# A change to a kernel

A Trainium2 kernel in Tile for eight cores. Each change is traced through the code before it is run; then its result is given, and at the end why.

## The inputs

From the reference program:

~~~python
D_MODEL = 1024
BATCH = 1
SEQ = 2048
DEPTH = 1
SSM_WIDTH = D_MODEL // 2
SSM_GROUP = 16
SSM_GROUPS = SSM_WIDTH // SSM_GROUP
SSM_STATE = 64
ATTN_HEADS = 8
ATTN_HEAD_DIM = 64
ATTN_WIDTH = ATTN_HEADS * ATTN_HEAD_DIM
Q_BLOCK = 128
LN_EPS = 1e-5
DEEPNORM_ALPHA = (2.0 * DEPTH) ** 0.25
DEEPNORM_BETA = (8.0 * DEPTH) ** -0.25
IN_SPLITS = (SSM_WIDTH, SSM_WIDTH, ATTN_WIDTH, ATTN_WIDTH, ATTN_WIDTH, ATTN_HEADS,
             ATTN_WIDTH, D_MODEL, D_MODEL)
IN_COLS = sum(IN_SPLITS)
kernel_name = "hybrid_s5_fox_gated_deepnorm"
~~~

The reference program's inputs, by name, type and shape, before any split over the cores:

~~~text
x: bfloat16 [1, 2048, 1024]
c: bfloat16 [1, 1024]
w_ada: bfloat16 [1, 1024, 3072]
b_ada: bfloat16 [1, 3072]
w_in: bfloat16 [1, 1024, 5128]
b_f: bfloat16 [1, 8]
lam_re: bfloat16 [1, 32, 64]
lam_im: bfloat16 [1, 32, 64]
log_dt: bfloat16 [1, 32]
ssm_b_re: bfloat16 [1, 32, 64, 16]
ssm_b_im: bfloat16 [1, 32, 64, 16]
ssm_c_re: bfloat16 [1, 32, 16, 64]
ssm_c_im: bfloat16 [1, 32, 16, 64]
ssm_d: bfloat16 [1, 512]
w_glu: bfloat16 [1, 512, 1024]
w_proj_ssm: bfloat16 [1, 512, 1024]
w_proj_attn: bfloat16 [1, 512, 1024]
w_out: bfloat16 [1, 1024, 1024]
ln_g: bfloat16 [1, 1024]
ln_b: bfloat16 [1, 1024]
~~~

## The kernel

This version passes the check below.

~~~python
import math
from contextlib import ExitStack
from concourse import bass, mybir
from concourse.masks import make_identity
F32 = mybir.dt.float32
BF = mybir.dt.bfloat16
ACT = mybir.ActivationFunctionType
OP = mybir.AluOpType
AX = mybir.AxisListType
S8 = ("core_a", "core_b", "hbm")
ALPHA = 2.0 ** 0.25
LN_EPS = 1e-5
MAGIC = 12582912.0
NEG = -1.0e30
GROUPS = [list(range(8))]
TWO_PI = 2 * math.pi * (1 - 2e-7)
def input_shard_spec():
    return {
        "w_ada": (None, None, S8),
        "b_ada": (None, S8),
        "lam_re": (None, S8, None),
        "lam_im": (None, S8, None),
        "log_dt": (None, S8),
        "ssm_b_re": (None, S8, None, None),
        "ssm_b_im": (None, S8, None, None),
        "ssm_c_re": (None, S8, None, None),
        "ssm_c_im": (None, S8, None, None),
        "ssm_d": (None, S8),
    }
def kernel(tc, ins, outs):
    nc = tc.nc
    st = ExitStack()
    with st:
        st.enter_context(nc.allow_non_contiguous_dma("small parameter loads"))
        st.enter_context(nc.allow_low_precision("bf16 compute"))
        st.enter_context(tc.manual_schedule())
        _body(tc, nc, ins, outs[0], st)
def _body(tc, nc, ins, out, st):
    V, A, G, T, SP = nc.vector, nc.scalar, nc.gpsimd, nc.tensor, nc.sync
    cst = st.enter_context(tc.sbuf_pool(name="cst", bufs=1))
    big = st.enter_context(tc.sbuf_pool(name="big", bufs=1))
    tmp = st.enter_context(tc.sbuf_pool(name="tmp", bufs=2))
    psm = st.enter_context(tc.psum_pool(name="psm", bufs=3))
    psx = st.enter_context(tc.psum_pool(name="psx", bufs=2))
    pss = st.enter_context(tc.psum_pool(name="pss", bufs=2))
    pso = st.enter_context(tc.psum_pool(name="pso", bufs=1))
    SZ = {F32: 4, BF: 2}
    cur = [0]
    place = {}
    def bt(name, shape, dt, at=None):
        n = SZ[dt]
        for d in shape[1:]:
            n *= d
        n = (n + 31) // 32 * 32
        if at is None:
            off = cur[0]
            cur[0] += n
        else:
            off = place[at[0]] + at[1]
        place[name] = off
        return big.tile(list(shape), dt, name=name, offset=off)
    def mm(shape=(128, 512), dt=F32):
        return psm.tile(list(shape), dt, name="mm", tag="mm")
    def ct(name, shape, dt=F32):
        return cst.tile(list(shape), dt, name=name)
    def sync_dep(later, earlier):
        tc.add_manual_dep(later.ins, earlier.ins.name,
                          mybir.DependencyInfo(mybir.DependencyClass.Sync, mybir.DependencyReason.DATA), reason="pace")
    modr = bt("modr", [16, 384], F32)
    qkr = bt("qkr", [128, 2, 8, 256], BF)
    vr = bt("vr", [128, 8, 132], BF)
    xdr = bt("xdr", [64, 8, 2, 256], BF)
    yr = bt("yr", [64, 8, 2, 256], BF)
    orv = [bt("orv0", [64, 8, 128], BF), bt("orv1", [64, 8, 128], BF)]
    x_sb = bt("x_sb", [128, 2, 1024], BF)
    wada = bt("wada", [128, 8, 384], BF)
    wqk = bt("wqk", [128, 8, 1024], BF)
    wxs0 = bt("wxs0", [128, 8, 512], BF)
    wvf = bt("wvf", [128, 8, 520], BF)
    wzs = bt("wzs", [128, 8, 512], BF)
    wza = bt("wza", [128, 8, 512], BF)
    wg = bt("wg", [128, 8, 2048], BF)
    zs = bt("zs", [128, 4, 256], BF)
    za = bt("za", [64, 8, 256], BF)
    gt = bt("gt", [128, 16, 256], BF)
    place["dead"] = cur[0]
    cur[0] += 8224
    qks = bt("qks", [64, 2, 8, 256], BF)
    shared = [modr[:], qkr[0:64], vr[:], xdr[:], yr[:], orv[0][:]]
    ccx = tc.collective(replica_groups=GROUPS, shared_outs=shared, sems=6)
    cc = ccx.__enter__()
    s_mod, s_qk, s_v, s_x, s_y, s_o = cc.sems
    cT = ct("cT", [128, 8], BF)
    SP.dma_start(out=cT[:], in_=ins["c"][0, :].rearrange("(p k) -> p k", k=8))
    wada_v = ins["w_ada"][0, :, :].rearrange("(p k) n -> p k n", k=8)
    A.dma_start(out=wada[:], in_=wada_v)
    onesb = ct("onesb", [128, 128], BF)
    V.memset(onesb[:], 1.0)
    warm = ct("warm", [1, 2])
    V.memset(warm[:], 0.0)
    A.activation(warm[:], warm[:], ACT.Tanh)
    lr = ct("lr", [128, 4], BF)
    li = ct("li", [128, 4], BF)
    ldt = ct("ldt", [128, 4], BF)
    G.dma_start(out=ldt[:], in_=ins["log_dt"][0, :].partition_broadcast(128))
    for h in range(2):
        G.dma_start(out=lr[h * 64:(h + 1) * 64, :], in_=ins["lam_re"][0, :, :].rearrange("g n -> n g"))
        G.dma_start(out=li[h * 64:(h + 1) * 64, :], in_=ins["lam_im"][0, :, :].rearrange("g n -> n g"))
    pid = nc.sync.partition_id()
    for b in range(2):
        SP.dma_start(out=x_sb[:, b, :], in_=ins["x"][0, bass.ds(pid * 128 + b * 1024, 128), :])
    bada = ct("bada", [1, 384], BF)
    SP.dma_start(out=bada[:], in_=ins["b_ada"][:, :])
    win = ins["w_in"][0].rearrange("(k p) n -> p k n", p=128)
    B1 = ct("B1", [128, 4, 16], BF)
    B2 = ct("B2", [128, 4, 16], BF)
    cnat = ct("cnat", [64, 2, 64], BF)
    d16 = ct("d16", [16, 4], BF)
    def param_loads():
        G.dma_start(out=B1[0:64], in_=ins["ssm_b_re"][0].rearrange("g n h -> n g h"))
        G.dma_start(out=B1[64:128], in_=ins["ssm_b_im"][0].rearrange("g n h -> n g h"))
        G.dma_start(out=B2[0:64], in_=ins["ssm_b_im"][0].rearrange("g n h -> n g h"))
        G.dma_start(out=B2[64:128], in_=ins["ssm_b_re"][0].rearrange("g n h -> n g h"))
        G.dma_start(out=cnat[:, 0, :], in_=ins["ssm_c_re"][0].rearrange("g h n -> (g h) n"))
        G.dma_start(out=cnat[:, 1, :], in_=ins["ssm_c_im"][0].rearrange("g h n -> (g h) n"))
        G.dma_start(out=d16[:], in_=ins["ssm_d"][0, :].rearrange("(g h) -> h g", g=4))
    def paced(o, i):
        d = SP.dma_start(out=o, in_=i)
        sync_dep(d, wl[-2])
        wl.append(d)
    identf = ct("identf", [128, 128])
    make_identity(nc, identf[:])
    ident = ct("ident", [128, 128], BF)
    G.tensor_copy(ident[:], identf[:])
    onesf = ct("onesf", [128, 128])
    V.memset(onesf[:], 1.0)
    sel8 = ct("sel8", [16, 8])
    G.affine_select(out=sel8[:], in_=onesf[0:16, 0:8], pattern=[[-2, 8]], compare_op=OP.is_ge, fill=0.0, base=0, channel_multiplier=1)
    G.affine_select(out=sel8[:], in_=sel8[:], pattern=[[2, 8]], compare_op=OP.is_ge, fill=0.0, base=1, channel_multiplier=-1)
    mhalf = ct("mhalf", [128, 2])
    V.memset(mhalf[:], -0.5)
    one0 = ct("one0", [1, 2], BF)
    V.memset(one0[:], 0.0)
    V.memset(one0[:, 0:1], 1.0)
    zb = ct("zb", [1, 272], BF)
    V.memset(zb[:], 0.0)
    qa = qkr[:, 0].rearrange("p r (b f) -> p b r f", b=2)
    ka = qkr[:, 1].rearrange("p r (b f) -> p b r f", b=2)
    kio = ct("kio", [128, 9])
    G.iota(kio[:], pattern=[[1, 9]], base=0, channel_multiplier=0, allow_small_or_imprecise_dtypes=True)
    cio = ct("cio", [128, 257])
    G.iota(cio[:], pattern=[[1, 257]], base=0, channel_multiplier=0, allow_small_or_imprecise_dtypes=True)
    V.memset(qkr[64:128], 0.0)
    def dummies(n):
        dmy = pso.tile([128, 260], F32, name="po", tag="po")
        for _ in range(n):
            T.matmul(dmy[:, 0:128], lhsT=onesb[:], rhs=onesb[:], start=True, stop=True)
    dummies(44)
    cf = ct("cf", [128, 8])
    A.activation(cf[:], cT[:], ACT.Tanh, scale=0.5)
    V.scalar_tensor_tensor(out=cf[:], in0=cf[:], scalar=1.0, in1=cT[:], op0=OP.add, op1=OP.mult)
    V.tensor_scalar(out=cf[:], in0=cf[:], scalar1=0.5, scalar2=None, op0=OP.mult)
    chl = ct("chl", [128, 8, 2], BF)
    V.tensor_copy(chl[:, :, 0], cf[:])
    V.tensor_tensor(out=chl[:, :, 1], in0=cf[:], in1=chl[:, :, 0], op=OP.subtract)
    tb = {}
    def frac(t, r):
        V.tensor_scalar(out=r, in0=t, scalar1=MAGIC, scalar2=MAGIC, op0=OP.add, op1=OP.subtract)
        V.tensor_tensor(out=t, in0=t, in1=r, op=OP.subtract)
    def tables():
        dt_ = ct("dt_", [128, 4])
        A.activation(dt_[:], ldt[:], ACT.Exp)
        a_ = ct("a_", [128, 4])
        V.tensor_tensor(out=a_[:], in0=lr[:], in1=dt_[:], op=OP.mult)
        tn = ct("tn", [128, 4])
        A.activation(tn[:], a_[:], ACT.Tanh, scale=0.5)
        f1 = ct("f1", [128, 4])
        rnd = ct("rnd", [128, 4, 9])
        ph = ct("ph", [128, 4, 9])
        V.scalar_tensor_tensor(out=f1[:], in0=li[:], scalar=1.0 / (2 * math.pi), in1=dt_[:], op0=OP.mult, op1=OP.mult)
        frac(f1[:], rnd[:, :, 0])
        V.tensor_tensor(out=ph[:], in0=f1[:].unsqueeze(2).to_broadcast([128, 4, 9]),
                        in1=kio[:].unsqueeze(1).to_broadcast([128, 4, 9]), op=OP.mult)
        frac(ph[:], rnd[:])
        yield
        em1 = ct("em1", [128, 4])
        V.tensor_scalar(out=em1[:], in0=tn[:], scalar1=-1.0, scalar2=1.0, op0=OP.mult, op1=OP.add)
        V.reciprocal(em1[:], em1[:])
        V.scalar_tensor_tensor(out=em1[:], in0=tn[:], scalar=2.0, in1=em1[:], op0=OP.mult, op1=OP.mult)
        cs = ct("cs", [128, 4, 9])
        V.tensor_scalar(out=cs[:], in0=ph[:], scalar1=0.25, scalar2=None, op0=OP.add)
        frac(cs[:], rnd[:])
        sinT = bt("sinT", [128, 4, 257], F32)
        cosT = bt("cosT", [128, 4, 257], F32)
        rT = bt("rT", [128, 4, 257], F32, at=("dead", 0))
        for g in range(4):
            V.tensor_scalar(out=sinT[:, g, :], in0=cio[:], scalar1=ph[:, g, 8:9], scalar2=None, op0=OP.mult)
        yield
        frac(sinT[:], rT[:])
        yield
        V.tensor_scalar(out=cosT[:], in0=sinT[:], scalar1=0.25, scalar2=None, op0=OP.add)
        frac(cosT[:], rT[:])
        yield
        shf = ct("shf", [128, 4])
        A.activation(shf[:], f1[:], ACT.Sin, scale=TWO_PI / 2)
        sn = ct("sn", [128, 4, 9])
        A.activation(sn[:], ph[:], ACT.Sin, scale=TWO_PI)
        A.activation(cs[:], cs[:], ACT.Sin, scale=TWO_PI)
        A.activation(sinT[:], sinT[:], ACT.Sin, scale=TWO_PI)
        A.activation(cosT[:], cosT[:], ACT.Sin, scale=TWO_PI)
        mg = ct("mg", [128, 4, 9])
        V.memset(mg[:, :, 0], 1.0)
        V.tensor_scalar(out=mg[:, :, 1], in0=em1[:], scalar1=1.0, scalar2=None, op0=OP.add)
        V.tensor_tensor(out=mg[:, :, 2], in0=mg[:, :, 1], in1=mg[:, :, 1], op=OP.mult)
        V.tensor_tensor(out=mg[:, :, 3:5], in0=mg[:, :, 1:3], in1=mg[:, :, 2:3].to_broadcast([128, 4, 2]), op=OP.mult)
        V.tensor_tensor(out=mg[:, :, 5:9], in0=mg[:, :, 1:5], in1=mg[:, :, 4:5].to_broadcast([128, 4, 4]), op=OP.mult)
        den = ct("den", [128, 4])
        t4 = ct("t4", [128, 4])
        V.tensor_tensor(out=den[:], in0=lr[:], in1=lr[:], op=OP.mult)
        V.tensor_tensor(out=t4[:], in0=li[:], in1=li[:], op=OP.mult)
        V.tensor_tensor(out=den[:], in0=den[:], in1=t4[:], op=OP.add)
        V.reciprocal(den[:], den[:])
        yield
        Pr = ct("Pr", [128, 4, 9])
        Pi = ct("Pi", [128, 4, 9])
        V.tensor_tensor(out=Pr[:], in0=mg[:], in1=cs[:], op=OP.mult)
        V.tensor_tensor(out=Pi[:], in0=mg[:], in1=sn[:], op=OP.mult)
        am1 = ct("am1", [128, 4])
        V.tensor_tensor(out=am1[:], in0=em1[:], in1=cs[:, :, 1], op=OP.mult)
        V.scalar_tensor_tensor(out=t4[:], in0=shf[:], scalar=-2.0, in1=shf[:], op0=OP.mult, op1=OP.mult)
        V.tensor_tensor(out=am1[:], in0=am1[:], in1=t4[:], op=OP.add)
        cr = ct("cr", [128, 4])
        ci = ct("ci", [128, 4])
        V.tensor_tensor(out=cr[:], in0=am1[:], in1=lr[:], op=OP.mult)
        V.tensor_tensor(out=t4[:], in0=Pi[:, :, 1], in1=li[:], op=OP.mult)
        V.tensor_tensor(out=cr[:], in0=cr[:], in1=t4[:], op=OP.add)
        V.tensor_tensor(out=cr[:], in0=cr[:], in1=den[:], op=OP.mult)
        V.tensor_tensor(out=ci[:], in0=Pi[:, :, 1], in1=lr[:], op=OP.mult)
        V.tensor_tensor(out=t4[:], in0=am1[:], in1=li[:], op=OP.mult)
        V.tensor_tensor(out=ci[:], in0=ci[:], in1=t4[:], op=OP.subtract)
        V.tensor_tensor(out=ci[:], in0=ci[:], in1=den[:], op=OP.mult)
        yield
        V.tensor_scalar(out=B2[0:64], in0=B2[0:64], scalar1=-1.0, scalar2=None, op0=OP.mult)
        X1 = ct("X1", [128, 4, 16])
        X2 = ct("X2", [128, 4, 16])
        X3 = ct("X3", [128, 4, 16])
        crb = cr[:].unsqueeze(2).to_broadcast([128, 4, 16])
        cib = ci[:].unsqueeze(2).to_broadcast([128, 4, 16])
        V.tensor_tensor(out=X1[:], in0=B1[:], in1=crb, op=OP.mult)
        V.tensor_tensor(out=X3[:], in0=B2[:], in1=cib, op=OP.mult)
        V.tensor_tensor(out=X1[:], in0=X1[:], in1=X3[:], op=OP.add)
        V.tensor_tensor(out=X2[:], in0=B2[:], in1=crb, op=OP.mult)
        V.tensor_tensor(out=X3[:], in0=B1[:], in1=cib, op=OP.mult)
        V.tensor_tensor(out=X2[:], in0=X2[:], in1=X3[:], op=OP.subtract)
        cn2 = ct("cn2", [64, 2, 128], BF)
        V.tensor_copy(cn2[:, 0, 0:64], cnat[:, 0, :])
        V.tensor_scalar(out=cn2[:, 0, 64:128], in0=cnat[:, 1, :], scalar1=-1.0, scalar2=None, op0=OP.mult)
        V.tensor_copy(cn2[:, 1, 0:64], cn2[:, 0, 64:128])
        V.tensor_scalar(out=cn2[:, 1, 64:128], in0=cnat[:, 0, :], scalar1=-1.0, scalar2=None, op0=OP.mult)
        yield
        def bk(t, lo, hi):
            return t[:, :, lo:hi].unsqueeze(3).to_broadcast([128, 4, hi - lo, 16])
        def bh(t):
            return t.unsqueeze(2).to_broadcast([128, 4, 8, 16])
        prd = bt("prd", [128, 4, 8, 16], F32, at=("wada", 0))
        prd2 = bt("prd2", [128, 4, 8, 16], F32, at=("wada", 2048))
        PrR = ct("PrR", [128, 4, 8])
        PiR = ct("PiR", [128, 4, 8])
        for s in range(8):
            G.tensor_copy(PrR[:, :, s], Pr[:, :, 7 - s])
            G.tensor_copy(PiR[:, :, s], Pi[:, :, 7 - s])
        WT = bt("WT", [128, 4, 15, 16], BF)
        V.memset(WT[:], 0.0)
        WTt = bt("WTt", [128, 4, 8, 16], BF)
        yield
        prdP = bt("prdP", [128, 4, 8, 16], F32, at=("dead", 4128))
        prdP2 = bt("prdP2", [128, 4, 8, 16], F32, at=("dead", 4128 + 2048))
        WTv = ((WT[:, :, 0:8, :], PrR, PiR, OP.add), (WTt[:], PiR, PrR, OP.subtract))
        for o, a, b2, op in WTv:
            V.tensor_tensor(out=prd[:], in0=bk(a, 0, 8), in1=bh(X1[:]), op=OP.mult)
            V.tensor_tensor(out=prd2[:], in0=bk(b2, 0, 8), in1=bh(X2[:]), op=OP.mult)
            V.tensor_tensor(out=o, in0=prd[:], in1=prd2[:], op=op)
            yield
        pc = psx.tile([128, 2, 64], BF, name="px", tag="px")
        for i in range(2):
            T.transpose(pc[:, i, :], cn2[:, i, :], ident[0:64, 0:64])
        dsel = ct("dsel", [16, 8, 16], BF)
        V.tensor_copy(dsel[:], ident[0:16, 0:16].unsqueeze(1).to_broadcast([16, 8, 16]))
        pd = psx.tile([128, 4], F32, name="px", tag="px")
        T.matmul(pd[:], lhsT=dsel[:].rearrange("p s h -> p (s h)"), rhs=d16[:], start=True, stop=True)
        C12 = ct("C12", [128, 2, 64], BF)
        V.tensor_copy(C12[:], pc[:])
        dsf = ct("dsf", [128, 4])
        V.tensor_copy(dsf[:], pd[:])
        tb.update(cosT=cosT, sinT=sinT, mg=mg, C12=C12, dsf=dsf)
        yield
        C1 = C12[:, 0, :].rearrange("p (g h) -> p g h", g=4)
        C2 = C12[:, 1, :].rearrange("p (g h) -> p g h", g=4)
        Gm = bt("Gm", [128, 4, 8, 16], BF)
        Gt = bt("Gt", [128, 4, 8, 16], BF)
        for o, x, y, op in ((Gm[:], C1, C2, OP.add), (Gt[:], C2, C1, OP.subtract)):
            G.tensor_tensor(out=prdP[:], in0=bk(Pr, 1, 9), in1=bh(x), op=OP.mult)
            G.tensor_tensor(out=prdP2[:], in0=bk(Pi, 1, 9), in1=bh(y), op=OP.mult)
            G.tensor_tensor(out=o, in0=prdP[:], in1=prdP2[:], op=op)
            yield
        tb.update(Gm=Gm, Gt=Gt, WT=WT, WTt=WTt)
    def tables2():
        WT, WTt, C12, dsf = tb["WT"], tb["WTt"], tb["C12"], tb["dsf"]
        WE = bt("WE", [128, 4, 2, 128], BF)
        MT = bt("MT", [128, 4, 128], BF)
        for g in range(4):
            pw = psx.tile([128, 2, 128], BF, name="px", tag="px")
            T.transpose(pw[:, 0, :], WT[:, g, 0:8, :].rearrange("p s h -> p (s h)"), ident[:])
            T.transpose(pw[:, 1, :], WTt[:, g].rearrange("p s h -> p (s h)"), ident[:])
            pl = psx.tile([128, 128], F32, name="px", tag="px")
            wflat = WT[:, g].rearrange("p s h -> p (s h)")
            for t in range(8):
                T.matmul(pl[:, t * 16:(t + 1) * 16], lhsT=wflat[:, (7 - t) * 16:(7 - t) * 16 + 128], rhs=C12[:, 0, g * 16:(g + 1) * 16],
                         start=True, stop=True)
            A.copy(WE[:, g], pw[:])
            V.scalar_tensor_tensor(out=MT[:, g, :], in0=identf[:], scalar=dsf[:, g:g + 1], in1=pl[:], op0=OP.mult, op1=OP.add)
            yield
        tb.update(WE=WE, MT=MT)
    tg1 = tables()
    def adv(g, n=1):
        for _ in range(n):
            next(g, None)
    adv(tg1, 1)
    pm = mm((2, 384))
    for k in range(8):
        T.matmul(pm[:], lhsT=chl[:, k, :], rhs=wada[:, k, :], start=(k == 0), stop=False)
    T.matmul(pm[:], lhsT=one0[:], rhs=bada[:], start=False, stop=True)
    dummies(110)
    mods = ct("mods", [2, 384])
    mcp = A.copy(mods[:], pm[:])
    wl = []
    for i in range(4):
        wl.append(SP.dma_start(out=wqk[:, 2 * i:2 * i + 2], in_=win[:, 2 * i:2 * i + 2, 1024:2048]))
        if i == 0:
            sync_dep(wl[0], mcp)
        if i >= 2:
            sync_dep(wl[i], wl[i - 2])
    bfb = ct("bfb", [128, 8], BF)
    SP.dma_start(out=bfb[:], in_=ins["b_f"][0, :].partition_broadcast(128))
    paced(wvf[:, 0:4], win[:, 0:4, 2048:2568])
    paced(wvf[:, 4:8], win[:, 4:8, 2048:2568])
    paced(wxs0[:, 0:4], win[:, 0:4, 0:512])
    paced(wxs0[:, 4:8], win[:, 4:8, 0:512])
    inc = cc.remote_dma_broadcast_einops(modr[:], mods[:], remote_sem=s_mod, repeat="R p f -> S (R p) f")
    cc.wait_inc(s_mod, inc, acquire=[modr[:]])
    zf = ct("zf", [128, 128])
    G.memset(zf[:], 0.0)
    mqk = ct("mqk", [128, 128], BF)
    G.affine_select(out=mqk[:], in_=zf[:], pattern=[[-1, 128]], compare_op=OP.is_ge, fill=NEG, base=0, channel_multiplier=1)
    mkq = ct("mkq", [128, 128], BF)
    G.affine_select(out=mkq[:], in_=zf[:], pattern=[[1, 128]], compare_op=OP.is_ge, fill=NEG, base=0, channel_multiplier=-1)
    triu = ct("triu", [128, 128])
    G.affine_select(out=triu[:], in_=onesf[:], pattern=[[1, 128]], compare_op=OP.is_ge, fill=0.0, base=0, channel_multiplier=-1)
    mv = ct("mv", [128, 2, 2])
    bst = ct("bst", [128, 2, 2, 6])
    for b in range(2):
        for c in range(2):
            V.bn_stats(bst[:, b, c, :], x_sb[:, b, c * 512:(c + 1) * 512])
        V.bn_aggr(mv[:, b, :], bst[:, b])
    rstd = ct("rstd", [128, 2])
    V.tensor_scalar(out=rstd[:], in0=mv[:, :, 1], scalar1=LN_EPS, scalar2=None, op0=OP.add)
    G.tensor_tensor(out=rstd[:], in0=rstd[:], in1=mhalf[:], op=OP.pow)
    param_loads()
    G.memset(qkr[64:65, 1], 1.0)
    nmr = ct("nmr", [128, 2])
    V.scalar_tensor_tensor(out=nmr[:], in0=mv[:, :, 0], scalar=-1.0, in1=rstd[:], op0=OP.mult, op1=OP.mult)
    nmhl = ct("nmhl", [128, 2, 2], BF)
    V.tensor_copy(nmhl[:, :, 0], nmr[:])
    V.tensor_tensor(out=nmhl[:, :, 1], in0=nmr[:], in1=nmhl[:, :, 0], op=OP.subtract)
    pnm = psx.tile([2, 256], F32, name="px", tag="px")
    for b in range(2):
        T.matmul(pnm[:, b * 128:(b + 1) * 128], lhsT=nmhl[:, b, :], rhs=ident[:], start=True, stop=True)
    nmrow = bt("nmrow", [2, 2, 256], BF, at=("qks", 1024))
    A.copy(nmrow[:], pnm[:].unsqueeze(1).to_broadcast([2, 2, 256]))
    dg = bt("dg", [128, 2, 2, 128], BF, at=("qks", 0))
    for b in range(2):
        V.tensor_scalar(out=dg[:, b, 0, :], in0=identf[:], scalar1=rstd[:, b:b + 1], scalar2=None, op0=OP.mult)
        V.scalar_tensor_tensor(out=dg[:, b, 1, :], in0=identf[:], scalar=rstd[:, b:b + 1], in1=dg[:, b, 0, :],
                               op0=OP.mult, op1=OP.subtract)
    pst = psx.tile([128, 512], F32, name="px", tag="px")
    pstv = pst[:, 0:24].rearrange("p (b r) -> p b r", b=3)
    for b in range(3):
        T.matmul(pstv[:, b, :], lhsT=modr[:, b * 128:(b + 1) * 128], rhs=sel8[:], start=True, stop=True)
    adv(tg1, 2)
    tl = ct("tl", [128, 24])
    shsc = ct("shsc", [128, 8])
    V.tensor_copy(tl[:].rearrange("p (r b) -> p b r", b=3), pstv)
    V.tensor_scalar(out=shsc[:], in0=tl[:, 8:16], scalar1=1.0, scalar2=None, op0=OP.add)
    ptr = [mm((128, 2, 256)) for _ in range(3)] + [psx.tile([128, 2, 256], F32, name="px", tag="px")]
    for kp in range(4):
        T.matmul(ptr[kp][:].rearrange("p i f -> p (i f)"), lhsT=onesb[0:2, :], rhs=nmrow[:].rearrange("p i f -> p (i f)"),
                 start=True, stop=False, skip_group_check=True)
    for kp in range(4):
        for i in range(2):
            k = kp * 2 + i
            for b in range(2):
                o = ptr[kp][:, i, b * 128:(b + 1) * 128]
                xb = x_sb[:, b, k * 128:(k + 1) * 128]
                last = i == 1 and b == 1
                T.matmul(o, lhsT=xb, rhs=dg[:, b, 0, :], start=False, stop=False, skip_group_check=True)
                T.matmul(o, lhsT=xb, rhs=dg[:, b, 1, :], start=False, stop=last, skip_group_check=True)
    eighth = bt("eighth", [16, 3, 128], F32, at=("wada", 4096))
    V.tensor_scalar(out=eighth[:], in0=sel8[:, 5:8].unsqueeze(2).to_broadcast([16, 3, 128]), scalar1=0.125, scalar2=None, op0=OP.mult)
    uT = bt("uT", [128, 8, 256], BF)
    u32 = bt("u32", [128, 8, 256], F32, at=("gt", 0))
    uL = bt("uL", [128, 8, 256], BF, at=("zs", 0))
    for dst in (uT, u32):
        for k in range(8):
            src = ptr[k // 2][:, k % 2, :]
            if (k // 2) % 2:
                V.tensor_scalar(out=dst[:, k, :], in0=src, scalar1=shsc[:, k:k + 1], scalar2=tl[:, k:k + 1], op0=OP.mult, op1=OP.add)
            else:
                A.activation(dst[:, k, :], src, ACT.Identity, scale=shsc[:, k:k + 1], bias=tl[:, k:k + 1])
    for kp in range(4):
        G.tensor_tensor(out=uL[:, 2 * kp:2 * kp + 2, :], in0=u32[:, 2 * kp:2 * kp + 2, :], in1=uT[:, 2 * kp:2 * kp + 2, :], op=OP.subtract)
    wxs = bt("wxs", [128, 8, 512], BF, at=("gt", 0))
    def wxs_perm(eng, k0, k1):
        for k in range(k0, k1):
            eng.tensor_copy(wxs[:, k, :].rearrange("p (j h g) -> p j g h", j=8, g=4),
                            wxs0[:, k, :].rearrange("p (j g h) -> p j g h", j=8, g=4))
    vs = bt("vs", [128, 8, 132], BF)
    G.memset(qkr[96:99, 0], 1.0)
    wxs_perm(V, 0, 8)
    adv(tg1, 7)
    for t in range(2):
        for hp in range(2):
            p = mm((128, 2, 256))
            for i in range(2):
                c0 = t * 512 + (hp * 2 + i) * 128
                for k in range(8):
                    T.matmul(p[:, i, :], lhsT=wqk[:, k, c0:c0 + 128], rhs=uT[:, k, :], start=(k == 0), stop=(k == 7))
            dst = qks[:, t, hp * 4:hp * 4 + 4, :].rearrange("p (a b) f -> p b a f", b=2)
            A.activation(dst[:, 0], p[0:64], ACT.Copy, scale=0.125 if t == 0 else 1.0)
            A.activation(dst[:, 1], p[64:128], ACT.Copy, scale=0.125 if t == 0 else 1.0)
    inc = cc.remote_dma_broadcast_einops(qkr[0:64], qks[:], remote_sem=s_qk, rearrange="R p t S f -> S p t R f")
    cc.wait_inc(s_qk, inc, acquire=[qkr[0:64]])
    paced(wzs[:, 0:4], win[:, 0:4, 512:1024])
    paced(wzs[:, 4:8], win[:, 4:8, 512:1024])
    fl = ct("fl", [128, 2, 8])
    for b in range(2):
        p = mm()
        pf = mm((128, 8))
        for k in range(8):
            T.matmul(p[:], lhsT=uT[:, k, b * 128:(b + 1) * 128], rhs=wvf[:, k, 0:512], start=(k == 0), stop=(k == 7))
            T.matmul(pf[:], lhsT=uT[:, k, b * 128:(b + 1) * 128], rhs=wvf[:, k, 512:520], start=(k == 0), stop=(k == 7))
        V.tensor_tensor(out=fl[:, b, :], in0=pf[:], in1=bfb[:], op=OP.add)
        A.copy(vs[:, :, b * 64:(b + 1) * 64], p[:].rearrange("p (h d) -> p h d", h=8))
    fa = ct("fa", [128, 2, 8])
    V.scalar_tensor_tensor(out=fa[:], in0=fl[:], scalar=-1.0, in1=fl[:], op0=OP.mult, op1=OP.max)
    A.activation(fa[:], fa[:], ACT.Exp, scale=-1.0)
    A.activation(fa[:], fa[:], ACT.Ln, bias=1.0)
    V.scalar_tensor_tensor(out=vs[:].bitcast(F32)[:, :, 64:66].rearrange("p h b -> p b h"), in0=fl[:], scalar=0.0, in1=fa[:],
                           op0=OP.min, op1=OP.subtract)
    inc = cc.remote_dma_broadcast_einops(vr[:], vs[:], remote_sem=s_v, rearrange="R p S f -> S p R f")
    cc.wait_inc(s_v, inc, acquire=[vr[:]])
    xs = bt("xs", [64, 4112], BF)
    xsv = xs[:, 0:4096].rearrange("p (r l f) -> p r l f", r=8, l=2)
    for jp in range(2):
        p = mm()
        for i in range(2):
            j = jp * 2 + i
            for k in range(8):
                T.matmul(p[:, i * 256:(i + 1) * 256], lhsT=wxs[:, k, j * 128:(j + 1) * 128], rhs=uT[:, k, :], start=(k == 0), stop=False)
                T.matmul(p[:, i * 256:(i + 1) * 256], lhsT=wxs[:, k, j * 128:(j + 1) * 128], rhs=uL[:, k, :], start=False, stop=(k == 7))
        x32 = bt("x32_%d" % jp, [128, 2, 256], F32, at=("dead", 2048 * jp))
        pv = p[:].rearrange("p (i c s) -> p i s c", i=2, s=8)
        A.copy(x32[:].rearrange("p i (s c) -> p i s c", s=8), pv)
        xo = xsv[:, 4 * jp:4 * jp + 4].rearrange("p (i h) l f -> p h i l f", h=2)
        for h in range(2):
            A.copy(xo[:, h, :, 0, :].rearrange("p i (s c) -> p i s c", s=8), pv[h * 64:h * 64 + 64])
        for h in range(2):
            V.tensor_tensor(out=xo[:, h, :, 1, :], in0=x32[h * 64:h * 64 + 64], in1=xo[:, h, :, 0, :], op=OP.subtract)
    inc = cc.remote_dma_broadcast_einops(xdr[:], xsv, remote_sem=s_x, rearrange="R p S l f -> S p R l f")
    cc.wait_inc(s_x, inc, acquire=[xdr[:]])
    paced(wza[:, 0:4], win[:, 0:4, 2568:3080])
    paced(wza[:, 4:8], win[:, 4:8, 2568:3080])
    for i in range(8):
        paced(wg[:, i:i + 1], win[:, i:i + 1, 3080:5128])
    wglu = bt("wglu", [128, 4, 1024], BF, at=("wxs0", 0))
    wgv = ins["w_glu"][0].rearrange("(r g h) n -> r h g n", g=4, h=16)
    for r in range(8):
        for hh in range(1):
            paced(wglu[(r % 2) * 64:(r % 2) * 64 + 64, r // 2, :], wgv[r])
    wps = bt("wps", [128, 4, 1024], BF, at=("wvf", 0))
    wpa = bt("wpa", [128, 4, 1024], BF, at=("wzs", 0))
    wo = bt("wo", [128, 8, 1024], BF, at=("wqk", 0))
    wpv = ins["w_proj_ssm"][0].rearrange("(k p) n -> p k n", p=128)
    wav = ins["w_proj_attn"][0].rearrange("(k p) n -> p k n", p=128)
    wov = ins["w_out"][0].rearrange("(k p) n -> p k n", p=128)
    for i in range(2):
        paced(wps[:, 2 * i:2 * i + 2], wpv[:, 2 * i:2 * i + 2])
    for i in range(4):
        paced(wo[:, 2 * i:2 * i + 2], wov[:, 2 * i:2 * i + 2])
    for i in range(2):
        paced(wpa[:, 2 * i:2 * i + 2], wav[:, 2 * i:2 * i + 2])
    lng = ct("lng", [128, 2, 1024], BF)
    paced(lng[:, 0, :], ins["ln_g"][0, :].partition_broadcast(128))
    paced(lng[:, 1, :], ins["ln_b"][0, :].partition_broadcast(128))
    def zgroup(w, j0, kind):
        p = mm((128, 2, 256))
        for i in range(2):
            for k in range(8):
                if kind == "g":
                    c0 = i * 1024 + j0 * 128
                else:
                    c0 = (j0 + i) * 128
                T.matmul(p[:, i, :], lhsT=w[:, k, c0:c0 + 128], rhs=uT[:, k, :], start=(k == 0), stop=(k == 7))
                if k == 3 or (k == 7 and i == 0):
                    yield
        if kind == "g":
            A.activation(gt[:, 2 * j0:2 * j0 + 2, :], p[:], ACT.Tanh, scale=0.5)
        else:
            th = tmp.tile([128, 2, 256], BF, name="th")
            A.activation(th[:], p[:], ACT.Tanh, scale=0.5)
            if kind == "s":
                V.scalar_tensor_tensor(out=zs[:, j0:j0 + 2, :], in0=th[:], scalar=1.0, in1=p[:], op0=OP.add, op1=OP.mult)
            else:
                for hh in range(2):
                    hs = slice(hh * 64, hh * 64 + 64)
                    V.scalar_tensor_tensor(out=za[:].rearrange("p (a b) f -> p b a f", b=2)[:, hh, j0:j0 + 2, :], in0=th[hs], scalar=1.0,
                                           in1=p[hs], op0=OP.add, op1=OP.mult)
        yield
    ss = {}
    def ssm_a():
        xl = bt("xl", [128, 4, 2, 256], BF, at=("wada", 0))
        xr2 = bt("xr2", [64, 8, 2, 256], BF, at=("xs", 0))
        for l in range(2):
            for b in range(2):
                eng = V if b else G
                eng.tensor_copy(xr2[:, :, l].rearrange("p s (b r c) -> p b r s c", b=2, r=8)[:, b],
                                xdr[:, :, l].rearrange("p r (s b c) -> p b r s c", s=8, b=2)[:, b])
        qs = [G, G]
        for s in range(8):
            qs[s % 2].dma_start(out=xl[s * 16:(s + 1) * 16].rearrange("h g l f -> h g (l f)"), in_=xr2[:, s].rearrange("p l f -> p (l f)"))
        ss["xl"] = xl
    def ssm_b():
        xl, WE, cosT, sinT, mg = ss["xl"], tb["WE"], tb["cosT"], tb["sinT"], tb["mg"]
        Ep = bt("Ep", [128, 4, 256], F32, at=("dead", 0))
        e2 = bt("e2", [128, 4, 256], F32, at=("dead", 4096))
        for gp in range(2):
            pe1 = psx.tile([128, 2, 256], F32, name="px", tag="px")
            pe2 = psx.tile([128, 2, 256], F32, name="px", tag="px")
            for i in range(2):
                g = gp * 2 + i
                T.matmul(pe1[:, i, :], lhsT=WE[:, g, 0, :], rhs=xl[:, g, 0, :], start=True, stop=True)
                T.matmul(pe2[:, i, :], lhsT=WE[:, g, 1, :], rhs=xl[:, g, 0, :], start=True, stop=True)
            gs = slice(gp * 2, gp * 2 + 2)
            V.tensor_tensor(out=Ep[:, gs, :], in0=pe1[:], in1=cosT[:, gs, 1:257], op=OP.mult)
            V.tensor_tensor(out=e2[:, gs, :], in0=pe2[:], in1=sinT[:, gs, 1:257], op=OP.mult)
            G.tensor_tensor(out=Ep[:, gs, :], in0=Ep[:, gs, :], in1=e2[:, gs, :], op=OP.add)
            yield
        H = bt("H", [128, 4, 257], F32, at=("xs", 0))
        G.memset(H[:, :, 0:1], 0.0)
        yield
        for g in range(4):
            V.tensor_tensor_scan(out=H[:, g, 1:257], data0=mg[:, g, 8:9].to_broadcast([128, 256]), data1=Ep[:, g, :], initial=0.0,
                                 op0=OP.mult, op1=OP.add)
            if g == 1:
                yield
        v1 = bt("v1", [128, 4, 256], BF, at=("dead", 0))
        v2 = bt("v2", [128, 4, 256], BF, at=("dead", 2048))
        G.tensor_tensor(out=v1[:], in0=H[:, :, 0:256], in1=cosT[:, :, 0:256], op=OP.mult)
        G.tensor_tensor(out=v2[:], in0=H[:, :, 0:256], in1=sinT[:, :, 0:256], op=OP.mult)
        ss.update(v1=v1, v2=v2)
        yield
    def ssm_c():
        xl, v1, v2, MT, Gm, Gt = ss["xl"], ss["v1"], ss["v2"], tb["MT"], tb["Gm"], tb["Gt"]
        yf = bt("yf", [128, 4, 256], F32, at=("dead", 4096))
        yl = bt("yl", [128, 4, 2, 256], BF, at=("qks", 0))
        ydr = bt("ydr", [64, 8, 2, 256], BF, at=("xs", 0))
        yq = bt("yq", [64, 8, 2, 256], BF, at=("xdr", 0))
        pys = []
        for gp in range(2):
            py = psx.tile([128, 2, 256], F32, name="px", tag="px")
            pys.append(py)
            for i in range(2):
                g = gp * 2 + i
                T.matmul(py[:, i, :], lhsT=MT[:, g, :], rhs=xl[:, g, 0, :], start=True, stop=False)
                T.matmul(py[:, i, :], lhsT=MT[:, g, :], rhs=xl[:, g, 1, :], start=False, stop=False)
                T.matmul(py[:, i, :], lhsT=Gm[:, g].rearrange("p t h -> p (t h)"), rhs=v1[:, g, :], start=False, stop=False)
                T.matmul(py[:, i, :], lhsT=Gt[:, g].rearrange("p t h -> p (t h)"), rhs=v2[:, g, :], start=False, stop=True)
        for gp in range(2):
            gs = slice(gp * 2, gp * 2 + 2)
            A.activation(yf[:, gs], pys[gp][:], ACT.Gelu_apprx_tanh)
        for gp in range(2):
            gs = slice(gp * 2, gp * 2 + 2)
            G.tensor_copy(yl[:, gs, 0], yf[:, gs])
            G.tensor_tensor(out=yl[:, gs, 1], in0=yf[:, gs], in1=yl[:, gs, 0], op=OP.subtract)
        qs = [G, G]
        for t in range(8):
            qs[t % 2].dma_start(out=ydr[:, t].rearrange("p l f -> p (l f)"), in_=yl[t * 16:(t + 1) * 16].rearrange("h g l f -> h g (l f)"))
        ss.update(ydr=ydr, yq=yq)
        yield
    def ssm_d():
        ydr, yq = ss["ydr"], ss["yq"]
        for l in range(2):
            for b in range(2):
                (V.tensor_copy if b else A.copy)(yq[:, :, l].rearrange("p r (b c t) -> p b r t c", b=2, t=8)[:, b],
                              ydr[:, :, l].rearrange("p t (b r c) -> p b r t c", b=2, r=8)[:, b])
        inc = cc.remote_dma_broadcast_einops(yr[:], yq[:], remote_sem=s_y, rearrange="R p S l f -> S p R l f")
        cc.wait_inc(s_y, inc, acquire=[yr[:]])
        yield
    tl_ = {}
    def gate_fold():
        gate = bt("gate", [128, 1024], F32, at=("wada", 0))
        pos = 0
        for r, c0 in ((0, 128), (1, 0), (2, 0)):
            p = psx.tile([128, 512], F32, name="px", tag="px")
            w = 384 - c0
            T.matmul(p[:, 0:w], lhsT=eighth[:, r, :], rhs=modr[:, c0:384], start=True, stop=True)
            A.copy(gate[:, pos:pos + w], p[:, 0:w])
            pos += w
        tl_["gate"] = gate
    def fold(k):
        G.tensor_tensor(out=wo[:, k, :], in0=wo[:, k, :], in1=tl_["gate"][:], op=OP.mult)
    def tail_ssm():
        yT = bt("yT", [128, 4, 2, 256], BF, at=("wza", 0))
        ys = bt("ys", [128, 4, 256], BF, at=("wza", 4096))
        yv = yr[:].rearrange("p (a b) l f -> p b a l f", b=2)
        for hh in range(2):
            V.tensor_copy(yT[hh * 64:hh * 64 + 64], yv[:, hh])
        yield
        for j in range(4):
            p = mm((128, 2, 256))
            for i in range(2):
                for l in range(i + 1):
                    for k in range(4):
                        T.matmul(p[:, i, :], lhsT=wglu[:, k, i * 512 + j * 128:i * 512 + (j + 1) * 128], rhs=yT[:, k, l, :],
                                 start=(k == 0 and l == 0), stop=(k == 3 and l == i))
                    yield
            tg = tmp.tile([128, 256], BF, name="tg")
            A.activation(tg[:], p[:, 1, :], ACT.Tanh, scale=0.5)
            gl = tmp.tile([128, 256], BF, name="gl")
            V.scalar_tensor_tensor(out=gl[:], in0=tg[:], scalar=1.0, in1=p[:, 0, :], op0=OP.add, op1=OP.mult)
            G.tensor_tensor(out=ys[:, j, :], in0=gl[:], in1=zs[:, j, :], op=OP.mult)
        yield
        ma = bt("ma", [128, 8, 256], BF, at=("xdr", 4096))
        for jp in range(4):
            p = mm((128, 2, 256))
            for i in range(2):
                j = jp * 2 + i
                for k in range(4):
                    T.matmul(p[:, i, :], lhsT=wps[:, k, j * 128:(j + 1) * 128], rhs=ys[:, k, :], start=(k == 0), stop=(k == 3))
                yield
            V.scalar_tensor_tensor(out=ma[:, 2 * jp:2 * jp + 2, :], in0=gt[:].rearrange("p (j i) f -> p i j f", i=2)[:, 0, 2 * jp:2 * jp + 2],
                                   scalar=1.0, in1=p[:], op0=OP.add, op1=OP.mult)
        tl_["ma"] = ma
        yield
    ah = ct("ah", [128, 2, 128], BF)
    V.tensor_scalar(out=ah[:, 0, :], in0=identf[:], scalar1=ALPHA, scalar2=None, op0=OP.mult)
    V.scalar_tensor_tensor(out=ah[:, 1, :], in0=identf[:], scalar=ALPHA, in1=ah[:, 0, :], op0=OP.mult, op1=OP.subtract)
    mv2 = ct("mv2", [128, 2, 2])
    bs2 = ct("bs2", [128, 2, 2, 6])
    rs2 = ct("rs2", [128, 2])
    def tail_attn(b):
        fin = bt("fin%d" % b, [128, 1024], BF, at=("dead", 2048 * b))
        og = bt("og%d" % b, [128, 4, 128], BF, at=("wza", 6144 + 1024 * b))
        bsl = slice(b * 128, (b + 1) * 128)
        for hh in range(2):
            V.tensor_tensor(out=og[hh * 64:hh * 64 + 64], in0=orv[b][:].rearrange("p (a b) f -> p b a f", b=2)[:, hh],
                            in1=za[:].rearrange("p (a b) f -> p b a f", b=2)[:, hh, :, bsl], op=OP.mult)
        yield
        mg_ = bt("mg_%d" % b, [128, 8, 128], BF, at=("xdr", 2048 * b))
        ma = tl_["ma"]
        for jq in range(2):
            p = mm((128, 4, 128))
            for i in range(4):
                j = jq * 4 + i
                for k in range(4):
                    T.matmul(p[:, i, :], lhsT=wpa[:, k, j * 128:(j + 1) * 128], rhs=og[:, k, :], start=(k == 0), stop=(k == 3))
                if i % 2:
                    yield
            js = slice(jq * 4, jq * 4 + 4)
            tq = tmp.tile([128, 4, 128], BF, name="tq")
            V.scalar_tensor_tensor(out=tq[:], in0=gt[:].rearrange("p (j i) f -> p i j f", i=2)[:, 1, js, bsl],
                                   scalar=1.0, in1=p[:], op0=OP.add, op1=OP.mult)
            V.tensor_tensor(out=mg_[:, js, :], in0=tq[:], in1=ma[:, js, bsl], op=OP.add)
        yield
        hp = []
        for hf in range(2):
            p = mm()
            hp.append(p)
            sl = slice(hf * 512, (hf + 1) * 512)
            for l in range(2):
                T.matmul(p[:], lhsT=ah[:, l, :], rhs=x_sb[:, b, sl], start=(l == 0), stop=False)
            for k in range(8):
                T.matmul(p[:], lhsT=mg_[:, k, :], rhs=wo[:, k, sl], start=False, stop=(k == 7))
                if k % 2:
                    yield
            V.bn_stats(bs2[:, b, hf, :], p[:])
        V.bn_aggr(mv2[:, b, :], bs2[:, b])
        V.tensor_scalar(out=rs2[:, b:b + 1], in0=mv2[:, b, 1:2], scalar1=LN_EPS, scalar2=None, op0=OP.add)
        G.tensor_tensor(out=rs2[:, b:b + 1], in0=rs2[:, b:b + 1], in1=mhalf[:, 0:1], op=OP.pow)
        yield
        for hf in range(2):
            sl = slice(hf * 512, (hf + 1) * 512)
            hn = bt("hn%d%d" % (b, hf), [128, 512], F32, at=("dead", 4096 + 2048 * hf))
            V.scalar_tensor_tensor(out=hn[:], in0=hp[hf][:], scalar=mv2[:, b, 0:1], in1=lng[:, 0, sl], op0=OP.subtract, op1=OP.mult)
            V.scalar_tensor_tensor(out=fin[:, sl], in0=hn[:], scalar=rs2[:, b:b + 1], in1=lng[:, 1, sl], op0=OP.mult, op1=OP.add)
        tl_["fin%d" % b] = fin
        yield
    z0 = zgroup(wzs, 0, "s")
    z1 = zgroup(wzs, 2, "s")
    lf = ct("lf", [128, 16])
    V.tensor_copy(lf[:].rearrange("p (b r) -> p r b", b=2), vr[:].bitcast(F32)[:, :, 64:66])
    adv(z0, 2)
    pcs = psx.tile([128, 32], F32, name="px", tag="px")
    T.matmul(pcs[:, 0:16], lhsT=triu[:], rhs=lf[:], start=True, stop=True)
    T.matmul(pcs[:, 16:32], lhsT=onesf[:], rhs=lf[:], start=True, stop=True)
    adv(z0, 2)
    tot = ct("tot", [128, 16])
    V.tensor_copy(tot[:], pcs[:, 16:32])
    pre = ct("pre", [128, 16])
    V.tensor_tensor_scan(out=pre[:], data0=onesf[:, 0:16], data1=tot[:], initial=0.0, op0=OP.mult, op1=OP.add)
    ncf = ct("ncf", [128, 16])
    V.tensor_tensor(out=ncf[:], in0=tot[:], in1=pre[:], op=OP.subtract)
    V.tensor_tensor(out=ncf[:], in0=ncf[:], in1=pcs[:, 0:16], op=OP.subtract)
    h3 = ct("h3", [128, 3, 16], BF)
    V.tensor_copy(h3[:, 0, :], ncf[:])
    V.tensor_tensor(out=ncf[:], in0=ncf[:], in1=h3[:, 0, :], op=OP.subtract)
    V.tensor_copy(h3[:, 1, :], ncf[:])
    V.tensor_tensor(out=ncf[:], in0=ncf[:], in1=h3[:, 1, :], op=OP.subtract)
    V.tensor_copy(h3[:, 2, :], ncf[:])
    adv(z1, 2)
    for q in range(4):
        pr_ = mm((3, 512))
        for b in range(4):
            T.matmul(pr_[:, b * 128:(b + 1) * 128], lhsT=h3[:, :, q * 4 + b], rhs=ident[:], start=True, stop=True)
        A.copy(ka[96:99, q // 2, (q % 2) * 4:(q % 2) * 4 + 4, :], pr_[:].rearrange("p (r f) -> p r f", r=4))
    vaug = bt("vaug", [128, 16, 65], BF, at=("vs", 0))
    G.memset(vaug[:, :, 64:65], 0.5)
    G.tensor_copy(vaug[:, :, 0:64].rearrange("p (b r) d -> p r b d", b=2), vr[:, :, 0:128].rearrange("p r (b d) -> p r b d", b=2))
    adv(z1, 3)
    adv(tg1, 30)
    ssm_a()
    def chain(*gs):
        for g in gs:
            yield from g
    def once(f, *a):
        f(*a)
        yield
    def lazy(f, *a):
        yield from f(*a)
    fill1 = chain(zgroup(wza, 0, "a"), tables2(), zgroup(wza, 2, "a"), zgroup(wg, 0, "g"),
                  lazy(ssm_b), zgroup(wg, 1, "g"), lazy(ssm_c), zgroup(wg, 2, "g"),
                  once(gate_fold), zgroup(wg, 3, "g"), lazy(ssm_d),
                  zgroup(wg, 4, "g"), once(fold, 0), zgroup(wg, 5, "g"), once(fold, 1), zgroup(wg, 6, "g"), once(fold, 2), zgroup(wg, 7, "g"),
                  once(fold, 3))
    KA = 99
    oT = bt("oT", [64, 16, 128], BF, at=("qks", 4096))
    def qblk(t, i):
        return t[0:KA, i // 8, i % 8, :]
    def max_units(q):
        mxp = tmp.tile([128, 4, 4], F32, name="mxp")
        V.memset(mxp[:], -3.0e38)
        for b in range(4):
            i = q * 4 + b
            nk = i + 1
            for kc in range((nk + 3) // 4):
                w = min(4, nk - kc * 4)
                ps = psx.tile([128, 512], F32, name="px", tag="px")
                diag = kc * 4 + w == nk
                kb = kc * 4
                T.matmul(ps[:, 0:w * 128], lhsT=qblk(qa, i), rhs=ka[0:KA, kb // 8, kb % 8:kb % 8 + w, :], start=True, stop=not diag)
                if diag:
                    T.matmul(ps[:, (w - 1) * 128:w * 128], lhsT=ident[:], rhs=mqk[:], start=False, stop=True)
                V.tensor_reduce(out=mxp[:, b, kc:kc + 1], in_=ps[:, 0:w * 128], axis=AX.X, op=OP.max)
                yield
        nm = tmp.tile([128, 4], BF, name="nm")
        V.tensor_reduce(out=nm[:], in_=mxp[:], axis=AX.X, op=OP.max, negate=True)
        yield
        pr_ = psx.tile([1, 512], F32, name="px", tag="px")
        for b in range(4):
            T.matmul(pr_[:, b * 128:(b + 1) * 128], lhsT=nm[:, b:b + 1], rhs=ident[:], start=True, stop=True)
        A.copy(qa[64:65, q // 2, (q % 2) * 4:(q % 2) * 4 + 4, :], pr_[:].rearrange("p (r f) -> p r f", r=4))
        yield
    def attn_chunk(q, mx, nmx, fl_, nfl, nfl2=None):
        po = pso.tile([128, 4, 65], F32, name="po", tag="po")
        T.matmul(po[:].rearrange("p a b -> p (a b)"), lhsT=zb[0:1, 0:128], rhs=zb[0:1, 0:260], start=True, stop=False, skip_group_check=True)
        nj = 4 * q + 4
        qv = qa[0:KA, q // 2, (q % 2) * 4:(q % 2) * 4 + 4, :]
        def av(j, pt, off):
            for b in range(off, 4):
                T.matmul(po[:, b, :], lhsT=pt[:, b * 128:(b + 1) * 128], rhs=vaug[:, j, :], start=False,
                         stop=(j == nj - 1), skip_group_check=True)
        prev = None
        for j in range(nj):
            off = max(0, j - 4 * q)
            ps = pss.tile([128, 512], F32, name="ps")
            dgl = j >= 4 * q
            T.matmul(ps[:, off * 128:512], lhsT=qblk(ka, j), rhs=qv[:, off:4, :], start=True, stop=not dgl)
            if dgl:
                T.matmul(ps[:, off * 128:off * 128 + 128], lhsT=ident[:], rhs=mkq[:], start=False, stop=True)
            pt = tmp.tile([128, 512], BF, name="pt")
            A.activation(pt[:, off * 128:512], ps[:, off * 128:512], ACT.Exp)
            if mx is not None:
                adv(mx, nmx)
            adv(fl_, nfl if j % 2 == 0 or nfl2 is None else nfl2)
            if prev is not None:
                av(*prev)
            prev = (j, pt, off)
        adv(fl_, 1)
        av(*prev)
        if mx is not None:
            adv(mx, 100)
        rc = tmp.tile([128, 4], F32, name="rc")
        V.reciprocal(rc[:], po[:, :, 64])
        on = tmp.tile([128, 4, 64], BF, name="on")
        V.tensor_tensor(out=on[:], in0=po[:, :, 0:64], in1=rc[:].unsqueeze(2).to_broadcast([128, 4, 64]), op=OP.mult)
        adv(fl_, 2)
        pt2 = psx.tile([64, 512], BF, name="px", tag="px")
        for b in range(4):
            T.transpose(pt2[:, b * 128:(b + 1) * 128], on[:, b, :], ident[:])
        V.tensor_copy(oT[:, 4 * q:4 * q + 4, :].rearrange("p r f -> p (r f)"), pt2[:])
    m0, m1, m2, m3 = (max_units(q) for q in range(4))
    adv(m0, 2)
    adv(fill1, 2)
    adv(m0, 2)
    adv(fill1, 2)
    adv(m0, 2)
    adv(m1, 2)
    attn_chunk(0, m1, 2, fill1, 2)
    attn_chunk(1, m2, 2, fill1, 2)
    inc = cc.remote_dma_broadcast_einops(orv[0][:], oT[:, 0:8, :], remote_sem=s_o, rearrange="R p S f -> S p R f")
    cc.wait_inc(s_o, inc, acquire=[orv[0][:]])
    attn_chunk(2, m3, 2, fill1, 2)
    adv(fill1, 100)
    ccx.__exit__(None, None, None)
    outr = [bt("outr%d" % b, [128, 8, 1024], BF, at=("wg", 16384 * b)) for b in range(2)]
    ccx = tc.collective(replica_groups=GROUPS, shared_outs=[outr[0][:], outr[1][:], orv[1][:]], sems=3)
    cc2 = ccx.__enter__()
    s_f0, s_o1, s_f1 = cc2.sems
    def send_fin(b, sem):
        inc = cc2.remote_dma_broadcast_einops(outr[b][:], tl_["fin%d" % b][:], remote_sem=sem, repeat="R p f -> S p R f")
        cc2.wait_inc(sem, inc, acquire=[outr[b][:]])
        ov = out[0, b * 1024:(b + 1) * 1024, :].rearrange("(r p) f -> p r f", p=128)
        for i in range(2):
            (SP if i else A).dma_start(out=ov[:, 4 * i:4 * i + 4], in_=outr[b][:, 4 * i:4 * i + 4])
    for k in range(4, 8):
        fold(k)
    fill2 = chain(tail_ssm(), lazy(tail_attn, 0))
    attn_chunk(3, None, 0, fill2, 2, 1)
    inc = cc2.remote_dma_broadcast_einops(orv[1][:], oT[:, 8:16, :], remote_sem=s_o1, rearrange="R p S f -> S p R f")
    cc2.wait_inc(s_o1, inc, acquire=[orv[1][:]])
    adv(fill2, 100)
    send_fin(0, s_f0)
    for _ in tail_attn(1):
        pass
    send_fin(1, s_f1)
    ccx.__exit__(None, None, None)
    print("SBUF", cur[0])
~~~

## The check

Each version is built for the chip and then run in the instruction-level simulator with its race detector on. The run must end, and the outputs must be finite and agree with the reference within bounds. A version can fail by a data race, a semaphore race, a deadlock, NaN or inf, wrong values, a read of memory that it has not written, or a refusal by the build. The simulator fills memory that was never written with NaN and refuses most reads of bytes that still belong to an earlier tile. Tile gives a tile its slot at its first write; tiles of one tag take their slots in the order in which the code first writes them, while other ready work may be reordered; a deadlock over slots is found when the kernel is built. The race detector takes semaphore waits and drains, with what follows from them, as order. Queue order serves between TensorE's matmuls and transposes, except in the row-tile case below; on another engine it does not order a compute instruction's write after an earlier compute instruction's read, whatever the distance. It also counts as data races, when nothing orders them, two engines on one PSUM bank and 32-partition quadrant, reads included; two matmuls from different row tiles of one tiling mode into one bank and quadrant; and two Pool instructions in which different Q7 cores both read or both write the same 16 partitions, the cores being counted from each operand's start partition. A wait on an engine's compute instruction covers its earlier compute instructions. Most reads of SBUF or PSUM bytes last written under another tensor's name are refused, padding included.

## Change 1, to the kernel above

~~~diff
--- before.py
+++ after.py
@@ -1,6 +1,8 @@
 import math
 from contextlib import ExitStack
 from concourse import bass, mybir
+from concourse.kernels.custom_comms.operand import DstId, get_peer_info, remote_transfer
+from concourse.libnrt import ArmIdentity
 from concourse.masks import make_identity
 F32 = mybir.dt.float32
 BF = mybir.dt.bfloat16
@@ -13,6 +15,7 @@
 MAGIC = 12582912.0
 NEG = -1.0e30
 GROUPS = [list(range(8))]
+ARMS = 128
 TWO_PI = 2 * math.pi * (1 - 2e-7)
 def input_shard_spec():
     return {
@@ -832,15 +835,31 @@
     adv(fill1, 100)
     ccx.__exit__(None, None, None)
     outr = [bt("outr%d" % b, [128, 8, 1024], BF, at=("wg", 16384 * b)) for b in range(2)]
-    ccx = tc.collective(replica_groups=GROUPS, shared_outs=[outr[0][:], outr[1][:], orv[1][:]], sems=3)
+    ccx = tc.collective(replica_groups=GROUPS, shared_outs=[outr[0][:], outr[1][:], orv[1][:]], sems=4)
     cc2 = ccx.__enter__()
-    s_f0, s_o1, s_f1 = cc2.sems
-    def send_fin(b, sem):
-        inc = cc2.remote_dma_broadcast_einops(outr[b][:], tl_["fin%d" % b][:], remote_sem=sem, repeat="R p f -> S p R f")
-        cc2.wait_inc(sem, inc, acquire=[outr[b][:]])
-        ov = out[0, b * 1024:(b + 1) * 1024, :].rearrange("(r p) f -> p r f", p=128)
-        for i in range(2):
-            (SP if i else A).dma_start(out=ov[:, 4 * i:4 * i + 4], in_=outr[b][:, 4 * i:4 * i + 4])
+    s_f0, s_o1, s_f1, s_f2 = cc2.sems
+    phys_of = {ArmIdentity(a, n=ARMS).logical: ArmIdentity(a, n=ARMS) for a in range(ARMS)}
+    def route(src, dst):
+        info = get_peer_info(src.pa, dst.pa)
+        return DstId(rid=info.peer_routing_id, pnc=info.peer_pid), info.peer_dma_mask
+    def send_fin(b, c0, c1, sem):
+        fin = tl_["fin%d" % b]
+        for arm in tc.SwitchCoreId([mybir.EngineType.Pool], n=ARMS):
+            rank = arm.logical % 8
+            base = arm.logical - rank
+            if rank:
+                to, mask = route(arm, phys_of[base])
+                cc2.remote_dma_fused([remote_transfer(dst_ids=[to], dma_engine_mask=mask, remote_sem=sem.sem,
+                                                      src=fin[:, c0:c1], dst=outr[b][:, rank, c0:c1])])
+            else:
+                total = sum(bin(route(phys_of[base + r], arm)[1]).count("1") for r in range(1, 8))
+                cc2.wait_inc(sem, total, acquire=[outr[b][:]])
+    def store_own(b):
+        SP.dma_start(out=out[0, b * 1024:b * 1024 + 128, :], in_=tl_["fin%d" % b][:])
+    def store_rest(b, c0, c1):
+        ov = out[0, b * 1024:(b + 1) * 1024, c0:c1].rearrange("(r p) f -> p r f", p=128)
+        A.dma_start(out=ov[:, 1:4], in_=outr[b][:, 1:4, c0:c1])
+        SP.dma_start(out=ov[:, 4:8], in_=outr[b][:, 4:8, c0:c1])
     for k in range(4, 8):
         fold(k)
     fill2 = chain(tail_ssm(), lazy(tail_attn, 0))
@@ -848,9 +867,15 @@
     inc = cc2.remote_dma_broadcast_einops(orv[1][:], oT[:, 8:16, :], remote_sem=s_o1, rearrange="R p S f -> S p R f")
     cc2.wait_inc(s_o1, inc, acquire=[orv[1][:]])
     adv(fill2, 100)
-    send_fin(0, s_f0)
+    send_fin(0, 0, 1024, s_f0)
+    store_own(0)
+    store_rest(0, 0, 1024)
     for _ in tail_attn(1):
         pass
-    send_fin(1, s_f1)
+    send_fin(1, 0, 512, s_f1)
+    send_fin(1, 512, 1024, s_f2)
+    store_own(1)
+    store_rest(1, 0, 512)
+    store_rest(1, 512, 1024)
     ccx.__exit__(None, None, None)
     print("SBUF", cur[0])
~~~

### Trace

1. The hunks, in order.
   - Imports: `DstId`, `get_peer_info`, `remote_transfer`, `ArmIdentity`. Constant: `ARMS = 128`.
   - Second collective: `sems=3` becomes `sems=4`, with new `s_f2`. Its shared outputs are still `outr[0]`, `outr[1]`, `orv[1]`.
   - `phys_of` and `route` give a destination id and a DMA engine mask for a pair of cores.
   - `send_fin(b, c0, c1, sem)`: the broadcast becomes a 128-arm switch on Pool. Arms with `rank` 1 to 7 send `fin[:, c0:c1]` to `outr[b][:, rank, c0:c1]` of the group's base core. The `rank` 0 arm waits.
   - `store_own(b)` writes rows b*1024 to b*1024+127 from the local `fin`. `store_rest` writes slots 1:4 from the ACT queue and 4:8 from the SP queue.
   - Calls: one send for b=0 and its stores, then, after `tail_attn(1)`, two half-width sends for b=1 and their stores.

2. Indices of the send. For the arm whose `.logical` is 0, `rank`=0 and `base`=0. For the arm whose `.logical` is 5, `rank`=5, `base`=0, and the destination is `phys_of[0]`. For the arm whose `.logical` is 127, `rank`=7 and `base`=120. `phys_of` is keyed by `.logical` over all 128 arms, so every `base` is present. `outr[b][:, rank, 0:1024]` is [128, 1024] and `fin` is [128, 1024] BF, so the shapes agree. The halves are [128, 512] on both sides.

3. Could the receiver's wait be met early? For b=0, `s_f0` is used by seven senders and one wait, and `total` adds the set bits of seven masks, r=1..7. `route(phys_of[base + r], arm)` takes the same source and destination pair as the sender, so the counts match if each engine in the mask raises the semaphore once. The Trainium skill's DMA page says that completion means the full count, since each participating engine posts its own increment. The wait asks for the whole sum. For b=1, the halves use `s_f1` and `s_f2`, so no increment of one half can fill the other's wait. What `remote_dma_fused` does with readiness of the receiver is not printed.

4. Is the region on rank 0 free when the data arrive? `outr` lies at ("wg", 0) and ("wg", 16384), each 8*1024*2 = 16384 bytes, together the 32768 bytes of `wg`. The last readers of `wg` are the `zgroup(wg, 7, "g")` matmuls, drained from `fill1` before the second collective is entered with `outr` among its shared outputs. An earlier broadcast in the same collective, for `orv[1]`, comes before the sends. The printed lines show no earlier reuse.

5. Source lifetime. `fin0` is at dead+0 and `fin1` at dead+2048, each 2048 bytes. `hn` occupies 4096 to 8191. `tail_attn(1)` runs after the first send and writes `fin1` and `hn1*`, none of which touch dead+0..2047. The late read of `fin0` by the remote DMA and by `store_own(0)` therefore meets no write.

6. Stores on rank 0. `store_own(0)` writes rows 0 to 127 from `fin0`, written on that core. `store_rest(0, 0, 1024)` reads slots 1 to 7, which the seven senders filled, behind `cc2.wait_inc(sem, total, acquire=[outr[b][:]])`. Slot 0 is never sent and never read. For b=1, slots 1 to 7 are read in columns 0:512 and 512:1024, after both waits in program order. DRAM rows from slots 1:4 (128 to 511) and 4:8 (512 to 1023) do not overlap. Rank 0's output is complete.

7. What happens on ranks 1 to 7? The send and the wait lie inside `for arm in tc.SwitchCoreId(...)`, but `store_rest(0, 0, 1024)` is called outside it, so every core issues `A.dma_start(out=ov[:, 1:4], in_=outr[b][:, 1:4, c0:c1])`. On rank 3, the question is who wrote `outr[0][:, 1:4]`. The previous version broadcast to all eight, through `repeat="R p f -> S p R f"`. Now every transfer has `dst_ids=[to]`, and `to` is always the route to `phys_of[base]`. No transfer names rank 3, and no local instruction writes `outr`.

8. What is in those bytes on rank 3? Their last writers are the loads `paced(wg[:, i:i + 1], win[:, i:i + 1, 3080:5128])`, for i=0..7, covering the whole region under the name `wg`. The two stores of `store_rest(0, ...)` thus read bytes last written under `wg` and never under `outr`. The check refuses such a read. The acquire that would claim the buffer sits in the `rank == 0` branch and is not run there. Entry to the collective lists `outr` in `shared_outs`; no printed line shows that entry writing it, so that cannot be counted as a write.

9. A second consequence on the same cores, if the read were let through: `store_own` on rank 3 puts its own rows into rows 0 to 127 and 1024 to 1151, and the remaining rows receive gate weights. Ranks 1 to 7 would hold finite wrong outputs. Whether all cores' outputs or only rank 0's are compared is not stated. This comes after the refused read.

10. Do the neighbours on the queues hang? Pool on ranks 1 to 7 waits on nothing in the arm beyond what the send itself needs, and rank 0 waits for senders that all run. No cycle appears in the printed lines.

11. Weighing. The data path to rank 0 closes: counts, slots and semaphores agree. The fault met first is on ranks 1 to 7, where `store_rest(0, 0, 1024)` reads an `outr[0]` that no transfer fills, over bytes of `wg`. It is certain on every schedule if all eight cores are checked for stale reads. Wrong values on those cores rank second. The remaining doubt is whether only rank 0 is held to these rules, or whether entry to the collective claims the shared buffers; in that case the version would pass. The forecast is a refused read of another tile's bytes.

Verdict before the run: it reads memory that it has not written, or goes out of bounds (chance of passing: 42 in 100).

### Result

The version read memory that it had not written, or went out of bounds.

~~~text
concourse.bass_interp.WorkerFailure: Worker process crashed during simulation: 2 (exit code 1), 4 (exit code 1), 5 (exit code 1)
Worker 2 raised RuntimeError: Attempt to read data for sbuf tensor outr0_1721 (id: 183) accessed memory that's potentially conflicting with
- wg_131 (line 64, id: 20)
(The other workers' errors are in this exception's `raised`, and on stderr.)
~~~

## Trying a fix

Steps 7 and 8 found this fault: workers 2, 4 and 5 read `outr0_1721` over bytes of `wg_131`, since only rank 0 receives. `store_rest` ran outside the rank test. Its reads must stay on rank 0, for both `outr[0]` and the halves of `outr[1]`.

~~~diff
--- before.py
+++ after.py
@@ -859,6 +859,7 @@
     def store_rest(b, c0, c1):
         ov = out[0, b * 1024:(b + 1) * 1024, c0:c1].rearrange("(r p) f -> p r f", p=128)
-        A.dma_start(out=ov[:, 1:4], in_=outr[b][:, 1:4, c0:c1])
-        SP.dma_start(out=ov[:, 4:8], in_=outr[b][:, 4:8, c0:c1])
+        for arm in tc.SwitchCoreId([mybir.EngineType.Pool], n=ARMS):
+            if arm.logical % 8 == 0:
+                G.dma_start(out=ov[:, 1:8], in_=outr[b][:, 1:8, c0:c1])
     for k in range(4, 8):
         fold(k)
~~~

Only the rank 0 arm reads `outr`, slots 1 to 7, after the announced counts; other ranks skip the read that was refused. Pool may hold at the first store before its small work in `tail_attn(1)`, but no sender needs that work, so no cycle appears. The risks are an ordinary DMA in a Pool arm, and a comparison of every core's output, since ranks 1 to 7 no longer hold a full one. The design suggests that rank 0 is what counts. Chance of passing: 66 in 100.

The patched version passed the check.

The pass confirms that confining the reads of `outr` to rank 0 cures the fault, and that ranks 1 to 7 may leave `out` incomplete; the patched version was not run on a chip. It gives up the split of these stores over the ACT and SP queues. Pool on rank 0 now waits for the first count before its `rs2` work in `tail_attn(1)`. `store_own` still runs on every core. The message is printed for worker 2 alone; that workers 4 and 5 failed on the same kind of read is inferred from the code, which gives them the same stores and no data.

## Why change 1 failed

The deciding rule is stated in the check: most reads of SBUF bytes last written under another tensor's name are refused. The message from worker 2 shows that a core other than rank 0 is held to it. Before the change, the broadcast with `repeat="R p f -> S p R f"` filled every slot of `outr` on every core, so the unconditional stores were covered. Order cannot replace that write: `cc2.wait_inc` executes nothing, and the join only pads the other arms to the largest count.

On a chip (not run) the failing version would likely move the stale bytes, with rank 0 correct, so only the checker objects.

The trace in hindsight. Steps 7 and 8 decided it.

Step 1, "The `rank` 0 arm waits", is false: the call only declares a coming count, and later accesses of the acquired buffers wait. Step 8, "The acquire that would claim the buffer sits in the `rank == 0` branch and is not run there", is false in its mechanism: the acquire claims nothing and executes on no core, and readers after the join get the padded count.

The first result settles two doubts of step 11: cores other than rank 0 are held to the read rule, and for that rule entry with `shared_outs` does not count as a write. The pass answers the question in step 9: ranks 1 to 7 leave rows 128 to 1023 and 1152 to 2047 of `out` unwritten in the patched version, so a full output on those cores is evidently not required.

To carry over. When a broadcast is replaced by sends to one core, check every read after the switch on the cores that no longer receive, above all where the receive buffer is a new name laid over an older tile.
